# A change to a kernel

A Trainium2 kernel in Tile for eight cores. Each change is traced through the code before it is run; then its result is given, and at the end why.

## The inputs

From the reference program:

~~~python
D_MODEL = 1024
BATCH = 1
SEQ = 1024
DEPTH = 1
FOURIER_GROUPS = 4
FOURIER_GROUP_DIM = 128
D_FOURIER = FOURIER_GROUPS * FOURIER_GROUP_DIM
D_CONV = D_MODEL
CONV_WIDTH = 3
N_BRANCHES = 2
D_IN_PROJ = D_FOURIER + 3 * D_CONV + N_BRANCHES * D_MODEL
N_EXPERTS = 16
EC_CAPACITY = 2
D_EXPERT = 2048
N_MOD = 6
RMS_EPS = 1e-6
kernel_name = "hybrid_fourier_shortconv_ecmoe_block"
_drawn_inputs = setup_float32
def setup_float32(seed: int = 0) -> dict:
    key = jax.random.key(0)
    ks = jax.random.split(key, 20)
    f32 = jnp.float32
    nrm = lambda k, shape, scale: (jax.random.normal(k, shape, f32) * scale).astype(f32)
    D = D_MODEL
    return {
        "x": nrm(ks[0], (BATCH, SEQ, D), 1.0),
        "c": nrm(ks[1], (BATCH, D), 1.0),
        "w_ada": nrm(ks[2], (DEPTH, D, N_MOD * D), 0.5 * D ** -0.5),
        "b_ada": nrm(ks[3], (DEPTH, N_MOD * D), 0.02),
        "g_norm_mix": 1.0 + nrm(ks[4], (DEPTH, D), 0.02),
        "w_in": nrm(ks[5], (DEPTH, D, D_IN_PROJ), D ** -0.5),
        "b_gate": nrm(ks[6], (DEPTH, N_BRANCHES * D), 0.02),
        "w_fourier": nrm(ks[7], (DEPTH, D_FOURIER, D), D_FOURIER ** -0.5),
        "w_conv": nrm(ks[8], (DEPTH, CONV_WIDTH, D_CONV), CONV_WIDTH ** -0.5),
        "w_conv_out": nrm(ks[9], (DEPTH, D_CONV, D), D_CONV ** -0.5),
        "w_o": nrm(ks[10], (DEPTH, D, D), D ** -0.5),
        "g_norm_moe": 1.0 + nrm(ks[11], (DEPTH, D), 0.02),
        "w_router": nrm(ks[12], (DEPTH, D, N_EXPERTS), D ** -0.5),
        "b_router": nrm(ks[13], (DEPTH, N_EXPERTS), 0.01),
        "w_gate_e": nrm(ks[14], (DEPTH, N_EXPERTS, D, D_EXPERT), D ** -0.5),
        "w_up_e": nrm(ks[15], (DEPTH, N_EXPERTS, D, D_EXPERT), D ** -0.5),
        "w_down_e": nrm(ks[16], (DEPTH, N_EXPERTS, D_EXPERT, D), D_EXPERT ** -0.5),
        "g_final": 1.0 + nrm(ks[17], (D,), 0.02),
    }
def setup_float32(seed=0):
    import zlib
    import numpy as np
    out = dict(_drawn_inputs(seed))
    spreads = {}
    factors = {'b_ada': 2.846,
     'g_norm_mix': 7.05,
     'b_gate': 8.0,
     'g_norm_moe': 53.294,
     'b_router': 64.0,
     'g_final': 8.56,
     'w_fourier': 3.914}
    for name, (base, spread) in spreads.items():
        noise = np.random.default_rng([zlib.crc32(name.encode()), seed]).standard_normal(out[name].shape)
        drawn = base * np.exp(spread * noise) if base else spread * noise
        out[name] = __import__('jax').numpy.asarray(drawn.astype(out[name].dtype))
    for name, factor in factors.items():
        out[name] = (out[name] * factor).astype(out[name].dtype)
    return out
def setup_inputs():
    return {k: jnp.asarray(v).astype(jnp.bfloat16) for k, v in setup_float32(0).items()}
~~~

## The kernel

This version passes the check below.

~~~python
import contextlib
import numpy as np
import ml_dtypes
import concourse.bass as bass
from concourse import mybir
from concourse.libnrt import PhysicalAddress
from concourse.replica_groups import get_dma_mask_from_physical, logical_to_physical_core_id
BF = mybir.dt.bfloat16
F16 = mybir.dt.float16
F32 = mybir.dt.float32
I32 = mybir.dt.int32
ALU = mybir.AluOpType
ACT = mybir.ActivationFunctionType
AX = mybir.AxisListType
G8 = [list(range(8))]
CORES = ("core_a", "core_b", "hbm")
OFF = {
    "wada": 0, "wfo": 0, "rfi": 8, "aT": 0, "P": 8,
    "xT": 12, "xh": 14, "junk": 16, "wco": 12, "yeB0": 12, "yeB1": 16, "yeB2": 20, "yeB3": 24, "yeB4": 26,
    "win": 28, "dft": 40, "h2a0": 28, "h2a1": 36, "yeA0": 28, "yeA1": 36, "y": 44,
    "wrow": 43, "hA": 48, "hB": 56, "ev0": 48, "ev1": 55, "fin": 64,
    "wo": 64,
    "sga": 80, "sgb": 82, "scv": 84, "sf": 86, "jk0": 80, "jk1": 82, "PT": 80, "pall": 84,
    "csb": 87, "cv": 91, "tcv": 96, "hf": 16, "ft": 24, "turn0": 43, "turn1": 45.25, "uu": 100, "u2": 102, "fcs": 103, "fcr": 105,
    "gm": 91, "zT": 87, "xr": 87, "h2": 89, "x1T": 93,
    "t1": 96, "t2": 100, "Pw": 100, "sil0": 87, "sil1": 89, "xe": 91,
    "xm": 107,
}
def input_shard_spec():
    return {
        "w_ada": (None, None, CORES),
        "b_ada": (None, CORES),
        "w_gate_e": (None, CORES, None, None),
        "w_up_e": (None, CORES, None, None),
        "w_down_e": (None, CORES, None, None),
    }
def _tables():
    bf = ml_dtypes.bfloat16
    s = np.arange(128, dtype=np.float64)[:, None]
    k = np.arange(260, dtype=np.float64)[None, :]
    dft = np.zeros((2, 128, 2, 260), np.float64)
    turn = np.zeros((2, 8))
    for half in range(2):
        th = 2 * np.pi * s * (2 * k + half) / 1024.0
        dft[half, :, 0] = np.cos(th) / 32
        dft[half, :, 1] = -np.sin(th) / 32
        ph = np.pi * (2 * np.arange(4) + half) / 4.0
        turn[half] = np.concatenate([np.cos(ph), np.sin(ph)])
    d = np.arange(128, dtype=np.float64)
    ph = 2 * np.pi * np.outer(d, d) / 128.0
    cst = np.zeros((128, 2, 128), np.float64)
    cst[:, 0] = np.cos(ph) / np.sqrt(128.0)
    cst[:, 1] = np.sin(ph) / np.sqrt(128.0)
    f = np.zeros((128, 27), np.float32)
    f[:, 18] = d
    f = np.stack([f] * 8)
    sel = np.zeros((8, 48, 2, 128), np.float64)
    for c in range(8):
        for e in range(2):
            for j in range(3):
                sel[c, 16 * j + 2 * c + e, e, :] = 1.0
        f[c, :, c % 2] = 1.0
        f[c, :, 19:27] = turn[c % 2]
        f[c, :, 16] = 1.0 if c % 2 == 0 else -1.0
        f[c, :, 17] = np.full(128, 7 - c, np.int32).view(np.float32)
    cst = cst.astype(bf)
    return (dft.astype(np.float16), cst, f, sel.astype(bf))
def kernel(tc, ins, outs):
    with tc.manual_schedule():
        _body(tc, ins, outs)
def _body(tc, ins, outs):
    nc = tc.nc
    pe, dve, act, pool_e, sp = nc.tensor, nc.vector, nc.scalar, nc.gpsimd, nc.sync
    out = outs[0]
    t_dft, t_cst, t_f, t_sel = _tables()
    d_dft = nc.inline_tensor(t_dft, name="k_dft")
    d_cst = nc.inline_tensor(t_cst, name="k_cst")
    d_f = nc.inline_tensor(t_f, name="k_f")
    d_sel = nc.inline_tensor(t_sel, name="k_sel")
    x = ins["x"][0]
    sync_dep = mybir.DependencyInfo(mybir.DependencyClass.Sync, mybir.DependencyReason.DATA)
    def after(inst, gate):
        tc.add_manual_dep(inst.ins, gate.ins.name, sync_dep, reason="pace")
    with contextlib.ExitStack() as es:
        keep = es.enter_context(tc.sbuf_pool(name="keep", bufs=1))
        pmm = es.enter_context(tc.psum_pool(name="pmm", bufs=1))
        psum = es.enter_context(tc.psum_pool(name="psum", bufs=1))
        rpool = es.enter_context(tc.sbuf_pool(name="rpool", bufs=1))
        wpool = es.enter_context(tc.sbuf_pool(name="wpool", bufs=1))
        def R(name, shape, dt):
            kb = OFF[name] if name in OFF else OFF[name.rstrip("0123456789")]
            return rpool.tile(shape, dt, name=name, offset=int(kb * 1024))
        def K(name, shape, dt):
            return keep.tile(shape, dt, name=name)
        n_mm = [0]
        def ps_mm(name):
            n_mm[0] += 1
            return pmm.tile([128, 512], F32, name=name, offset=(n_mm[0] % 4) * 2048)
        def ps_tp(name, dt=F16):
            return psum.tile([128, 8, 128], dt, name=name, tag="tp", bufs=2)
        def ps_sm(name):
            return psum.tile([128, 512], F32, name=name, tag="sm", bufs=2)
        ccol = K("ccol", [128, 8], BF)
        wada = R("wada", [128, 8, 768], BF)
        wa = ins["w_ada"][0].rearrange("(p k) n -> p k n", p=128)
        act.dma_start(out=ccol[:], in_=ins["c"][0, :].rearrange("(p k) -> p k", p=128))
        sp.dma_start(out=wada[:, 0:2, :], in_=wa[:, 0:2, :])
        pid = nc.partition_id()
        cst = K("cst", [128, 6, 128], BF)
        cst2 = K("cst2", [128, 3, 128], BF)
        ident, cosd, sind, tie0, iota = (cst[:, i, :] for i in range(5))
        tie1 = cst[:, 5, :].bitcast(F16)
        ones, id_16th, id_x16 = (cst2[:, i, :] for i in range(3))
        dve.memset(ones, 1.0)
        pool_e.affine_select(out=ident, in_=ones, pattern=[[1, 128]], compare_op=ALU.is_equal, fill=0.0, base=0, channel_multiplier=-1)
        pool_e.iota(iota, pattern=[[1, 128]], base=0, channel_multiplier=0, allow_small_or_imprecise_dtypes=True)
        wz = K("wz", [128, 512], BF)
        dve.memset(wz[:], 0.0)
        def warm(n, tag="tp"):
            ps = psum.tile([128, 512], F32, name="warm", tag=tag, bufs=2)
            for _ in range(n):
                pe.matmul(ps[:], wz[:, 0:128], wz[:], start=True, stop=True)
        marks = K("marks", [1, 8], F32)
        n_mark = [0]
        def mark():
            n_mark[0] += 1
            return pool_e.memset(marks[:, n_mark[0] - 1:n_mark[0]], 0.0)
        cf = K("cf", [128, 27], F32)
        sel = K("sel", [48, 2, 128], BF)
        sgn = cf[:, 16:17]
        blk = cf[:, 17:18].bitcast(I32)
        id16 = K("id16", [128, 128], F16)
        modc = K("modc", [128, 8, 6], F32)
        colr = K("colr", [128, 6], F32)
        rg = K("rg", [128, 8, 2, 128], F16)
        slr = K("slr", [128, 8, 2], F32)
        rc = K("rc", [128, 8, 128], F16)
        rf = K("rf", [128, 8, 64], BF)
        a2 = K("a2", [128, 1024], F16)
        b2 = K("b2", [128, 1024], F16)
        gf = K("gf", [128, 1024], F16)
        gfin = K("gfin", [128, 1024], BF)
        xhi = K("xhi", [128, 1024], F16)
        small = K("small", [128, 16], F32)
        mhalf = K("mhalf", [128, 1], F32)
        grow = K("grow", [8, 128], BF)
        vrow = K("vrow", [13, 128], BF)
        bada = K("bada", [6, 128], BF)
        gfrow = K("gfrow", [1, 1024], BF)
        wr = K("wr", [128, 8, 16], BF)
        br = K("br", [1, 16], BF)
        win = R("win", [128, 8, 768], BF)
        dft = R("dft", [128, 2, 2, 260], F16)
        xm = R("xm", [128, 1024], BF)
        wi = ins["w_in"][0].rearrange("(k p) n -> p k n", p=128)
        offs = {0: 512 + 2048, 1: 512, 2: None, 5: 512 + 1024}
        def load_win(j, ks=slice(0, 8)):
            o = offs[j]
            src = wi[:, :, bass.ds(pid * 128 + o, 128)] if o is not None else wi[:, :, bass.ds((pid // 2) * 128, 128)]
            return sp.dma_start(out=win[:, ks, j * 128:(j + 1) * 128], in_=src[:, ks, :])
        sp.dma_start(out=xm[:], in_=x[bass.ds(pid * 128, 128), :])
        for i in range(1, 4):
            sp.dma_start(out=wada[:, 2 * i:2 * i + 2, :], in_=wa[:, 2 * i:2 * i + 2, :])
        wrow = R("wrow", [8, 2048], BF)
        act.dma_start(out=wrow[:], in_=ins["w_router"][0].rearrange("(k p) e -> k (p e)", p=128))
        act.dma_start(out=cst[:, 1:3, :], in_=d_cst[:, :, :])
        act.dma_start(out=bada[:], in_=ins["b_ada"][0, :].rearrange("(j p) -> j p", j=6))
        load_win(0, slice(0, 7))
        pool_e.memset(mhalf[:], -0.5)
        pool_e.dma_start(out=cf[:], in_=d_f[bass.ds(pid, 1), :, :].rearrange("o p c -> p (o c)"))
        pool_e.dma_start(out=grow[:], in_=ins["g_norm_mix"][0, :].rearrange("(k p) -> k p", k=8))
        NW = 7
        order = []
        for e in range(2):
            for i in range(4):
                order += [(e, "g", i), (e, "u", i)]
            order += [(e, "d", i) for i in range(4)]
        place = ["W"] * 7 + [48, 56, 12, 20, 64, 72] + ["W"] * 7 + [64, 72] + ["W"] * 2
        chunks = {}
        loads = []
        def load_half(gate=None, quarter=None):
            j, h = divmod(len(loads), 2)
            e, kind, i = order[j]
            if h == 0 and quarter != 1:
                if place[j] == "W":
                    w = wpool.tile([128, 4096], BF, name=f"w{kind}{e}{i}", tag="w", bufs=NW)
                else:
                    w = rpool.tile([128, 4096], BF, name=f"w{kind}{e}{i}", offset=place[j] * 1024)
                chunks[e, kind, i] = w
            w = chunks[e, kind, i]
            dst = w[:].rearrange("p (k n) -> p k n", k=8)
            if kind == "d" and e and i >= 2:
                dst = w[:].rearrange("p (k n) -> p k n", k=16)[:, 8 * h:8 * h + 8, :]
                src = ins["w_down_e"][0, e, h * 1024:(h + 1) * 1024, 256 * i:256 * i + 256]
            elif kind == "d":
                n, kk = divmod(i, 2)
                dst = dst[:, 4 * h:4 * h + 4, :]
                src = ins["w_down_e"][0, e, kk * 1024 + h * 512:kk * 1024 + (h + 1) * 512, n * 512:(n + 1) * 512]
            else:
                dst = dst[:, :, h * 256:(h + 1) * 256]
                src = ins["w_gate_e" if kind == "g" else "w_up_e"][0, e, :, i * 512 + h * 256:i * 512 + (h + 1) * 256]
            src = src.rearrange("(k p) n -> p k n", p=128)
            if quarter is not None:
                dst, src = (a[:, 4 * quarter:4 * quarter + 4, :] for a in (dst, src))
            d = sp.dma_start(out=dst, in_=src)
            if gate is not None:
                after(d, gate)
            if len(loads) >= 4:
                after(d, loads[-4])
            if quarter != 0:
                loads.append(d)
        def load_chunk(gate=None):
            load_half(gate)
            load_half()
        hA = R("hA", [128, 8, 512], F16)
        hB = R("hB", [128, 8, 512], F16)
        hh = (hA, hB)
        cc_cm = tc.collective(replica_groups=G8, shared_outs=[modc[:], hA[:], hB[:], rg[:], rc[:], rf[:]], sems=9)
        cc = cc_cm.__enter__()
        sc = K("sc", [128, 8], F32)
        cT = K("cT", [128, 8], F16)
        ss = K("ss", [128, 4], F32)
        junk = R("junk", [128, 1024], BF)
        xh = R("xh", [128, 1024], F16)
        xT = R("xT", [128, 8, 128], F16)
        act.activation(sc[:], ccol[:], ACT.Sigmoid)
        dve.tensor_tensor(cT[:], sc[:], ccol[:], ALU.mult)
        act.activation(junk[:, 0:576], xm[:, 0:576], ACT.Square, accum_out=ss[:, 0:1])
        dve.scalar_tensor_tensor(junk[:, 576:1024], xm[:, 576:1024], 1.0, xm[:, 576:1024], ALU.mult, ALU.mult, accum_out=ss[:, 1:2])
        dve.tensor_copy(id16[:], ident)
        dve.tensor_tensor(ss[:, 2:3], ss[:, 0:1], ss[:, 1:2], ALU.add)
        dve.tensor_scalar(ss[:, 2:3], ss[:, 2:3], 1.0 / 1024, 1e-6, ALU.mult, ALU.add)
        pool_e.tensor_tensor(ss[:, 3:4], ss[:, 2:3], mhalf[:], ALU.pow)
        dve.tensor_scalar(xh[:], xm[:], ss[:, 3:4], None, ALU.mult)
        pr = ps_sm("pr")
        ptb = ps_sm("ptb")
        pbv = ptb[:].bitcast(BF)
        def matvec(ks):
            for k in ks:
                for j in range(6):
                    pe.matmul(pr[:, j:j + 1], wada[:, k, j * 128:(j + 1) * 128], cT[:, k:k + 1], start=(k == 0 and j == 0), stop=(k == 7 and j == 5))
        warm(9)
        pe.transpose(pbv[:, 0:6], bada[:], ident[0:6, 0:6])
        badaT = K("badaT", [128, 6], F32)
        dve.tensor_copy(badaT[:], pbv[:, 0:6])
        matvec((0, 1))
        warm(3)
        pt = ps_tp("pt_x")
        for k in range(8):
            pe.transpose(pt[:, k, :], xh[:, k * 128:(k + 1) * 128], id16[:])
        act.copy(xT[:, 0:4, :], pt[:, 0:4, :])
        dve.tensor_copy(xT[:, 4:8, :], pt[:, 4:8, :])
        def send_x(dst, k0, sem):
            inc = cc.remote_dma_broadcast_einops(dst, xT[:, k0:k0 + dst.shape[2] // 128, :].rearrange("p k t -> p (k t)"), remote_sem=sem, repeat="R p f -> S p R f")
            cc.wait_inc(sem, inc, acquire=[dst])
        send_x(hA[:, :, 0:256], 0, cc.sems[1])
        matvec((2, 3))
        warm(1)
        matvec((4, 5))
        warm(3)
        matvec((6, 7))
        dve.tensor_tensor(colr[:], pr[:, 0:6], badaT[:], ALU.add)
        inc = cc.remote_dma_broadcast_einops(modc[:], colr[:], remote_sem=cc.sems[0], repeat="R p f -> S p R f")
        cc.wait_inc(cc.sems[0], inc, acquire=[modc[:]])
        send_x(hA[:, :, 256:512], 2, cc.sems[7])
        send_x(hB[:, :, 0:256], 4, cc.sems[2])
        send_x(hB[:, :, 256:512], 6, cc.sems[8])
        mk = mark()
        after(load_win(0, slice(7, 8)), mk)
        load_win(1)
        sp.dma_start(out=vrow[8:11, :], in_=ins["w_conv"][0, :, bass.ds(pid * 128, 128)])
        sp.dma_start(out=vrow[0:8, :], in_=ins["g_norm_moe"][0, :].rearrange("(k p) -> k p", k=8))
        for h in range(2):
            sp.dma_start(out=vrow[11 + h:12 + h, :], in_=ins["b_gate"][0:1, bass.ds(pid * 256 + 128 * h, 128)])
        load_win(2)
        paced = []
        def load_paced(dst, src):
            d = sp.dma_start(out=dst, in_=src)
            if len(paced) >= 2:
                after(d, paced[-2])
            paced.append(d)
        sp.dma_start(out=dft[:, :, 0, :], in_=d_dft[bass.ds(pid % 2, 1), :, :, :].rearrange("o p c k -> p (o c) k"))
        load_win(5)
        paced.append(sp.dma_start(out=win[:, :, 384:640], in_=wi[:, :, bass.ds(pid * 256 + 3584, 256)]))
        wo = R("wo", [128, 8, 1024], BF)
        wfo = R("wfo", [128, 4, 1024], BF)
        for i in range(2):
            load_paced(wo[:, 4 * i:4 * i + 4, :], ins["w_o"][0, 512 * i:512 * (i + 1), :].rearrange("(k p) n -> p k n", p=128))
        sp.dma_start(out=br[:], in_=ins["b_router"][0:1, :])
        sp.dma_start(out=sel[:], in_=d_sel[bass.ds(pid, 1)].rearrange("o k e c -> k (o e) c"))
        sp.dma_start(out=gfrow[:], in_=ins["g_final"][:].rearrange("(o n) -> o n", o=1))
        ptg = ps_tp("pt_g", BF)
        pe.transpose(ptg[:, 0, 0:8], grow[:], ident[0:8, 0:8])
        gT = K("gT", [128, 8], F32)
        vT = K("vT", [128, 13], F32)
        wcol = K("wcol", [128, 3], F32)
        dve.tensor_copy(gT[:], ptg[:, 0, 0:8])
        for e in range(16):
            pe.transpose(ptg[:, 2, 8 * e:8 * e + 8], wrow[:].rearrange("k (p e) -> k p e", e=16)[:, :, e], ident[0:8, 0:8])
        warm(4)
        row = cf[:, 18:19]
        id512 = K("id512", [128, 128], BF)
        dve.tensor_scalar(id_16th, ident, 1.0 / 16, None, ALU.mult)
        dve.tensor_scalar(id_x16, ident, 16.0, None, ALU.mult)
        modf = modc[:].rearrange("p r j -> p (r j)")
        am = K("am", [128, 8], F32)
        dve.scalar_tensor_tensor(am[:], modf[:, 8:16], 1.0, gT[:], ALU.add, ALU.mult)
        def hv(k, lo=0, hi=8):
            return hh[k // 4][:, lo:hi, (k % 4) * 128:(k % 4 + 1) * 128]
        hf = R("hf", [128, 8, 4, 128], F16)
        for k in range(8):
            if k in (1, 5):
                act.activation(hv(k), hv(k), ACT.Identity, bias=modf[:, k:k + 1], scale=am[:, k:k + 1])
            else:
                dve.tensor_scalar(hv(k), hv(k), am[:, k:k + 1], modf[:, k:k + 1], ALU.mult, ALU.add)
        mod16 = K("mod16", [128, 56], F16)
        a2c = K("a2c", [128, 8], F32)
        r56 = K("r56", [56, 128], F16)
        ft = R("ft", [128, 512], F16)
        def fold(k):
            if k == 3:
                pool_e.tensor_scalar(ft[:].rearrange("p (t c) -> p t c", t=4), hv(k, 4, 8), sgn, None, ALU.mult)
                pool_e.tensor_tensor(hf[:, k, :, :], ft[:].rearrange("p (t c) -> p t c", t=4), hv(k, 0, 4), ALU.add)
            else:
                dve.scalar_tensor_tensor(hf[:, k, :, :], hv(k, 4, 8), sgn, hv(k, 0, 4), ALU.mult, ALU.add)
        def tok4(ap):
            return ap.rearrange("p (t c) -> p t c", t=4)
        def chan_part(j, ps, ks):
            for k in ks:
                for n in range(2):
                    pe.matmul(tok4(ps[n][:]), win[:, k, j * 128:(j + 1) * 128], hv(k, 4 * n, 4 * n + 4), start=(k == 0), stop=(k == 7))
        kA, kB = (0, 1, 2, 3), (4, 5, 6, 7)
        def chan(j, name):
            ps = [ps_mm(f"{name}{n}") for n in range(2)]
            chan_part(j, ps, kA + kB)
            return ps
        pc = [ps_mm(f"pc{n}") for n in range(2)]
        pv = [ps_mm(f"pv{n}") for n in range(2)]
        chan_part(0, pc, kA)
        chan_part(0, pc, kB[:2])
        warm(1)
        chan_part(0, pc, kB[2:])
        pe.transpose(ptg[:, 1, 0:13], vrow[:], ident[0:13, 0:13])
        chan_part(1, pv, kA + kB)
        for k in (0, 3, 1, 2):
            fold(k)
        dve.tensor_copy(vT[:], ptg[:, 1, 0:13])
        act.copy(wr[:], ptg[:, 2, :].rearrange("p (e k) -> p k e", k=8))
        dve.tensor_scalar(wcol[:], vT[:, 8:11], 2.0**-6, None, ALU.mult)
        dve.tensor_copy(mod16[:, 0:48], modf)
        dve.scalar_tensor_tensor(a2c[:], modf[:, 32:40], 1.0, vT[:, 0:8], ALU.add, ALU.mult)
        dve.tensor_copy(mod16[:, 48:56], a2c[:])
        for k in range(4, 8):
            fold(k)
        turned = [R(f"turn{i}", [128, 2, 260], F32) for i in range(2)]
        for i in range(2):
            for c in range(2):
                pool_e.tensor_tensor(turned[i][:, c, :].rearrange("p (j q) -> p j q", q=4), dft[:, c, 0, :].rearrange("p (j q) -> p j q", q=4), cf[:, 19 + 4 * i:23 + 4 * i].unsqueeze(1).to_broadcast([128, 65, 4]), ALU.mult)
        pool_e.tensor_tensor(dft[:, 0, 1, :], turned[0][:, 0, :], turned[1][:, 1, :], ALU.add)
        pool_e.tensor_tensor(dft[:, 1, 1, :], turned[0][:, 1, :], turned[1][:, 0, :], ALU.subtract)
        csb = R("csb", [128, 1024], F32)
        for n in range(2):
            act.copy(csb[:, n * 512:(n + 1) * 512], pc[n][:])
        cv = R("cv", [128, 1026], F32)
        dve.memset(cv[:, 0:1], 0.0)
        dve.memset(cv[:, 1025:1026], 0.0)
        for n in range(2):
            dve.tensor_tensor(cv[:, 1 + n * 512:513 + n * 512], pv[n][:], csb[:, n * 512:(n + 1) * 512], ALU.mult)
        tcv = R("tcv", [128, 1024], F32)
        def conv_step(i):
            if i == 0:
                dve.tensor_scalar(tcv[:], cv[:, 0:1024], wcol[:, 0:1], None, ALU.mult)
            else:
                dve.scalar_tensor_tensor(tcv[:], cv[:, i:1024 + i], wcol[:, i:i + 1], tcv[:], ALU.mult, ALU.add)
        uu = R("uu", [128, 4, 2, 128], BF)
        pt56 = ps_tp("pt56")
        pe.transpose(pt56[0:56, 0, :], mod16[:], id16[:])
        act.copy(r56[:], pt56[0:56, 0, :])
        pu = ps_sm("pu")[:].rearrange("p (t c) -> p t c", t=4)
        for t in (2, 3, 0, 1):
            for k in range(8):
                pe.matmul(pu[:, t, :], hf[:, k, t, :], win[:, k, 256:384], start=(k == 0), stop=(k == 7))
        u2 = R("u2", [128, 2, 128], F32)
        act.activation(u2[:], pu[:, 2:4, :], ACT.Copy, scale=cf[:, 0:1])
        act.activation(uu[:, 2, :, :], pu[:, 2:4, :], ACT.Copy, scale=cf[:, 1:2])
        act.activation(uu[:, 3, :, :], uu[:, 2, :, :], ACT.Copy, scale=-1.0)
        pool_e.tensor_scalar(tie0, iota, row, -(2.0**-120), ALU.is_lt, ALU.mult)
        pool_e.tensor_scalar(tie1, iota, row, 0.5, ALU.is_lt, ALU.subtract)
        pool_e.tensor_scalar(id512[:], ident, 512.0, None, ALU.mult)
        pool_e.tensor_tensor(tie1, tie1, id512[:], ALU.add)
        conv_step(0)
        conv_step(1)
        dve.tensor_tensor(uu[:, 0, :, :], pu[:, 0:2, :], u2[:], ALU.add)
        dve.tensor_tensor(uu[:, 1, :, :], pu[:, 0:2, :], u2[:], ALU.subtract)
        conv_step(2)
        wco = R("wco", [128, 8, 1024], BF)
        load_paced(wfo[:], ins["w_fourier"][0].rearrange("(k p) n -> p k n", p=128))
        for i in range(2):
            load_paced(wco[:, :, 512 * i:512 * (i + 1)], ins["w_conv_out"][0, :, 512 * i:512 * (i + 1)].rearrange("(k p) n -> p k n", p=128))
        def ps_wide(name):
            return psum.tile([128, 512], F32, name=name, tag="tp", bufs=2)
        def seg_bcast(b0, dst, halves=(0, 1), alloc=ps_sm, copy=(act.copy, act.copy)):
            for h in halves:
                ps = alloc(f"sb{b0}{h}")
                for m in range(4):
                    b = b0 + 4 * h + m
                    pe.matmul(ps[:, m * 128:(m + 1) * 128], id16[0:56, b:b + 1].to_broadcast([56, 128]), r56[:], start=True, stop=True)
                copy[h](dst[:, h * 512:(h + 1) * 512], ps[:])
        gm = R("gm", [128, 1024], F16)
        fcs = R("fcs", [128, 2, 257], BF)
        fcr = R("fcr", [128, 2, 257], BF)
        pfs = [ps_mm(f"pf{i}") for i in range(2)]
        pb = [ps_mm(f"pb{n}") for n in range(2)]
        chan_part(5, pb, kA)
        seg_bcast(16, gm)
        for i in range(2):
            pf = pfs[i]
            for odd in range(2):
                for st in range(2):
                    pe.matmul(pf[:, odd:257:2], uu[:, odd, st, :], dft[:, i, st, odd:257:2], start=(st == 0), stop=False)
                    pe.matmul(pf[:, odd:257:2], uu[:, 2 + (odd ^ i), st, :], dft[:, 1 - i, st, odd:257:2], start=False, stop=(st == 1))
            act.copy(fcs[:, i, :], pf[:, 0:257])
            act.activation(fcr[:, i, :], pf[:, 256::-1], ACT.Copy, scale=(-1.0 if i else 1.0))
        sga = R("sga", [128, 8, 128], F16)
        sgb = R("sgb", [128, 8, 128], F16)
        scv = R("scv", [128, 8, 128], F16)
        sf = R("sf", [128, 8, 64], BF)
        chan_part(5, pb, kB)
        scvf = scv[:].rearrange("p s f -> p (s f)")
        for n in range(2):
            dve.tensor_tensor(scvf[:, n * 512:(n + 1) * 512], pb[n][:], tcv[:, n * 512:(n + 1) * 512], ALU.mult)
        sff = sf[:].rearrange("p s f -> p (s f)")
        pf2 = ps_mm("pf2")
        pe.matmul(pf2[:, 0:256], cosd, fcs[:, 0, 0:256], start=True, stop=False)
        pe.matmul(pf2[:, 0:256], sind, fcs[:, 1, 0:256], start=False, stop=True)
        act.copy(sff[:, 0:256], pf2[:, 0:256])
        pf3 = ps_mm("pf3")
        pe.matmul(pf3[:, 0:257], cosd, fcr[:, 0, :], start=True, stop=False)
        pe.matmul(pf3[:, 0:257], sind, fcr[:, 1, :], start=False, stop=True)
        act.activation(sff[:, 256:512], pf3[:, 0:256], ACT.Copy, scale=cf[:, 0:1])
        dve.scalar_tensor_tensor(sff[:, 256:512], pf3[:, 1:257], cf[:, 1:2], sff[:, 256:512], ALU.mult, ALU.add)
        inc = cc.remote_dma_broadcast_einops(rc[:], scv[:], remote_sem=cc.sems[4], rearrange="R p S f -> S p R f")
        cc.wait_inc(cc.sems[4], inc, acquire=[rc[:]])
        inc = cc.remote_dma_broadcast_einops(rf[:], sf[:], remote_sem=cc.sems[3], rearrange="R p S f -> S p R f")
        cc.wait_inc(cc.sems[3], inc, acquire=[rf[:]])
        for k in range(8):
            dve.tensor_tensor(wo[:, k, :].bitcast(F16), wo[:, k, :], gm[:], ALU.mult)
        def gate(j, name, dst, recv, sem, bias):
            pg = chan(j, name)
            for n in range(2):
                act.activation(dst[:, 4 * n:4 * n + 4, :], tok4(pg[n][:]), ACT.Sigmoid, bias=bias)
            inc = cc.remote_dma_broadcast_einops(recv, dst[:], remote_sem=sem, rearrange="R p S f -> S p R f")
            cc.wait_inc(sem, inc, acquire=[recv])
        load_half(paced[-2])
        gate(3, "pga", sga, rg[:, :, 0, :], cc.sems[5], vT[:, 11:12])
        load_half(mark())
        gate(4, "pgb", sgb, rg[:, :, 1, :], cc.sems[6], vT[:, 12:13])
        cc_cm.__exit__(None, None, None)
        mk = mark()
        for j in range(9):
            load_half(mk if j == 0 else None)
        act.activation(small[:, 15:16], mhalf[:], ACT.Exp)
        rfi = R("rfi", [128, 4, 64, 2], BF)
        dve.tensor_copy(rfi[:], rf[:].rearrange("p (g h) j -> p g j h", h=2))
        sf16 = K("sf16", [128, 8], F16)
        a2w = K("a2w", [128, 8, 16], F16)
        rb = K("rb", [128, 16], F32)
        dve.tensor_copy(sf16[:], modf[:, 24:32])
        for k in range(8):
            dve.tensor_scalar(a2w[:, k, :], wr[:, k, :], a2c[:, k:k + 1], None, ALU.mult)
        t1 = R("t1", [128, 1024], F32)
        t2 = R("t2", [128, 1024], F32)
        zT = R("zT", [128, 8, 128], F16)
        t1v, t2v = (t[:].rearrange("p (m c) -> p m c", m=8) for t in (t1, t2))
        rgv = rg[:].rearrange("p r q c -> p (r q) c")
        pya = [ps_mm(f"pya{h}") for h in range(2)]
        pyb = [ps_mm(f"pyb{h}") for h in range(2)]
        for h in range(2):
            for m in range(4):
                for g in range(4):
                    c0 = (4 * h + m) * 128
                    pe.matmul(pya[h][:, m * 128:(m + 1) * 128], wfo[:, g, c0:c0 + 128], rfi[:, g, :, :].rearrange("p j h -> p (j h)"), start=(g == 0), stop=(g == 3))
            dve.scalar_tensor_tensor(t1v[:, 4 * h:4 * h + 4, :], tok4(pya[h][:]), 0.0625, rgv[:, 4 * h:4 * h + 4, :], ALU.mult, ALU.mult)
        for h in range(2):
            for m in range(4):
                for k in range(8):
                    c0 = (4 * h + m) * 128
                    pe.matmul(pyb[h][:, m * 128:(m + 1) * 128], wco[:, k, c0:c0 + 128], rc[:, k, :], start=(k == 0), stop=(k == 7))
            hs = slice(4 * h, 4 * h + 4)
            dve.scalar_tensor_tensor(t2v[:, hs, :], tok4(pyb[h][:]), 4.0, rgv[:, 8 + 4 * h:12 + 4 * h, :], ALU.mult, ALU.mult)
            dve.tensor_tensor(zT[:, hs, :], t1v[:, hs, :], t2v[:, hs, :], ALU.add)
        px = [ps_mm(f"px{m}") for m in range(2)]
        for m in range(2):
            pe.matmul(px[m][:], id_16th, xm[:, m * 512:(m + 1) * 512], start=True, stop=False)
        for kk in range(2):
            for m in range(2):
                for k in range(4 * kk, 4 * kk + 4):
                    pe.matmul(px[m][:], zT[:, k, :], wo[:, k, m * 512:(m + 1) * 512].bitcast(F16), start=False, stop=(k == 7))
        h2a = [R(f"h2a{n}", [128, 8, 512], F16) for n in range(2)]
        pall = R("pall", [48, 8, 128], BF)
        cc2_cm = tc.collective(replica_groups=G8, shared_outs=[t[:] for t in h2a] + [pall[:], slr[:]], sems=4)
        cc2 = cc2_cm.__enter__()
        x1T = R("x1T", [128, 8, 128], F16)
        ptx = [ps_tp("pt_x0"), ps_tp("pt_x1")]
        dve.tensor_copy(xhi[:, 0:512], px[0][:])
        act.copy(xhi[:, 512:1024], px[1][:])
        dve.scalar_tensor_tensor(t2[:, 0:512], xhi[:, 0:512], 1.0, xhi[:, 0:512], ALU.mult, ALU.mult, accum_out=small[:, 0:1])
        act.activation(t2[:, 512:1024], xhi[:, 512:1024], ACT.Square, accum_out=small[:, 1:2])
        for n in range(2):
            for k in range(4 * n, 4 * n + 4):
                pe.transpose(ptx[n][:, k, :], xhi[:, k * 128:(k + 1) * 128], id16[:])
            dve.tensor_copy(x1T[:, 4 * n:4 * n + 4, :], ptx[n][:, 4 * n:4 * n + 4, :])
        prb = ps_sm("prb")
        for k in range(8):
            pe.matmul(prb[:, 0:16], sf16[:, k:k + 1].to_broadcast([128, 128]), wr[:, k, :], start=(k == 0), stop=False)
        pe.matmul(prb[:, 0:16], ones[0:1, :], br[:], start=False, stop=True)
        act.copy(rb[:], prb[:, 0:16])
        dve.tensor_tensor(small[:, 2:3], small[:, 0:1], small[:, 1:2], ALU.add)
        dve.tensor_scalar(small[:, 2:3], small[:, 2:3], 0.25 / 256, 1e-6 / 256, ALU.mult, ALU.add)
        pool_e.tensor_tensor(small[:, 3:4], small[:, 2:3], mhalf[:], ALU.pow)
        pl = ps_sm("pl")
        for k in range(8):
            pe.matmul(pl[:, 0:16], x1T[:, k, :], a2w[:, k, :], start=(k == 0), stop=(k == 7))
        seg_bcast(48, a2, (0,), alloc=ps_mm, copy=(act.copy, dve.tensor_copy))
        r16s = small[:, 3:4]
        lg = K("lg", [128, 16], F32)
        dve.scalar_tensor_tensor(lg[:], pl[:, 0:16], r16s, rb[:], ALU.mult, ALU.add)
        nmx = small[:, 5:6]
        dve.tensor_reduce(nmx, lg[:], AX.X, ALU.max, negate=True)
        seg_bcast(48, a2, (1,), alloc=ps_mm, copy=(act.copy, dve.tensor_copy))
        ex = K("ex", [128, 16], F32)
        act.activation(ex[:], lg[:], ACT.Exp, bias=nmx, accum_out=small[:, 6:7])
        xr = R("xr", [128, 1024], F16)
        act.activation(xr[:, 0:512], px[0][:], ACT.Copy, scale=r16s)
        seg_bcast(24, b2, (0,), alloc=ps_wide)
        act.activation(xr[:, 512:1024], px[1][:], ACT.Copy, scale=r16s)
        seg_bcast(24, b2, (1,), alloc=ps_wide)
        warm(7, "sm")
        dve.reciprocal(small[:, 7:8], small[:, 6:7])
        dve.tensor_scalar(ex[:], ex[:], small[:, 7:8], 2.0**-55, ALU.mult, ALU.max)
        exi = ex[:].bitcast(I32)
        dve.tensor_scalar(exi, exi, 3, 1, ALU.logical_shift_left, ALU.logical_shift_right)
        dve.scalar_tensor_tensor(exi, exi, -8, blk.to_broadcast([128, 16]), ALU.bitwise_and, ALU.bitwise_or)
        pcs = K("pcs", [128, 48], BF)
        pr1 = K("pr1", [128, 16], F32)
        upper, upper1 = (t[:].bitcast(BF).rearrange("p (e two) -> p e two", two=2)[:, :, 1] for t in (ex, pr1))
        pool_e.tensor_copy(pcs[:, 0:16], upper)
        dve.tensor_tensor(pr1[:], ex[:], upper, ALU.subtract)
        pool_e.tensor_copy(pcs[:, 16:32], upper1)
        dve.tensor_tensor(pcs[:, 32:48], pr1[:], upper1, ALU.subtract)
        h2 = R("h2", [128, 1024], F16)
        dve.tensor_tensor(h2[:, 0:512], xr[:, 0:512], a2[:, 0:512], ALU.mult)
        ptp = ps_tp("pt_p", BF)
        pe.transpose(ptp[0:48, 0, :], pcs[:], ident)
        pT = K("pT", [48, 128], BF)
        dve.tensor_copy(pT[:], ptp[0:48, 0, :])
        inc = cc2.remote_dma_broadcast_einops(pall[:], pT[:], remote_sem=cc2.sems[0], repeat="R p f -> S p R f")
        cc2.wait_inc(cc2.sems[0], inc, acquire=[pall[:]])
        seg_bcast(40, gf)
        warm(3, "sm")
        for n in range(2):
            hs = slice(n * 512, (n + 1) * 512)
            if n:
                dve.tensor_tensor(h2[:, hs], xr[:, hs], a2[:, hs], ALU.mult)
            dve.tensor_tensor(h2[:, hs], h2[:, hs], b2[:, hs], ALU.add)
            inc = cc2.remote_dma_broadcast_einops(h2a[n][:], h2[:, hs], remote_sem=cc2.sems[(1, 3)[n]], repeat="R p f -> S p R f")
            cc2.wait_inc(cc2.sems[(1, 3)[n]], inc, acquire=[h2a[n][:]])
        mk = mark()
        nld = len(loads)
        while len(loads) < 26:
            load_half(mk if len(loads) == nld else None)
        pk = ps_sm("pk")
        for t in range(8):
            pe.matmul(pk[:, 2 * t:2 * t + 2], pall[:, t, :], sel[:, :, 0:1].rearrange("p e o -> p (e o)"), start=True, stop=True)
        kb = []
        for e in range(2):
            ps = pmm.tile([128, 2, 512], F32, name=f"kb{e}", offset=e * 4096)
            for n in range(2):
                pe.matmul(ps[:, n, :], sel[:, 0, :], pall[:, 4 * n:4 * n + 4, :].rearrange("p r c -> p (r c)"), start=True, stop=True)
            kb.append(ps[:].rearrange("p n (t c) -> p (n t) c", t=4))
        keyc = K("keyc", [128, 8, 2], F32)
        keyp = K("keyp", [128, 8, 2], F32)
        kv = K("kv", [128, 8, 2, 2], BF)
        ktmp = K("ktmp", [128, 8, 2], F32)
        slot = K("slot", [128, 8, 2], F32)
        sg = K("sg", [128, 8], F32)
        tc1 = K("tc1", [128, 8], F32)
        sh = K("sh", [128, 2, 8], F32)
        jk0 = R("jk0", [128, 1024], BF)
        jk1 = R("jk1", [128, 1024], BF)
        jkp = K("jkp", [128, 128], BF)
        P = R("P", [128, 2, 8, 128], BF)
        xe = R("xe", [128, 2, 8, 128], F16)
        val = K("val", [128, 2], F32)
        dve.tensor_copy(keyc[:].rearrange("p t e -> p (t e)"), pk[:, 0:16])
        def one_hot(eng, e, t):
            eng.tensor_scalar(P[:, e, t, :], iota, slot[:, t, e:e + 1], None, ALU.is_equal)
        def gather(pg, e, t, kh, last=7, first=None):
            for kk in range(4):
                pe.matmul(pg[kh][:, kk * 128:(kk + 1) * 128], h2a[kh][:, t, kk * 128:(kk + 1) * 128], P[:, e, t, :], start=(t == first and kk == 0), stop=(t == last and kk == 3))
        def filler(ps, n, start=False):
            for i in range(n):
                pe.matmul(ps[:], wz[:, 0:128], wz[:], start=(start and i == 0), stop=False)
        def gathered(pg, e):
            for kh in range(2):
                (dve.tensor_copy if kh else act.copy)(xe[:, e, 4 * kh:4 * kh + 4, :].rearrange("p k s -> p (k s)"), pg[kh][:])
        pg0 = [psum.tile([128, 512], F32, name=f"pg0{h}", tag="tp", bufs=2) for h in range(2)]
        filler(pg0[0], 1, start=True)
        filler(pg0[1], 5, start=True)
        k1 = []
        def k1_half(n):
            k1.append(ps_sm(f"k1{n}"))
            pe.matmul(k1[n][:], sel[:, 1, :], pall[:, 4 * n:4 * n + 4, :].rearrange("p r c -> p (r c)"), start=True, stop=True)
        signed = (0, 1, 3, 4, 6)
        full = (2, 5, 7)
        for t in signed:
            act.activation(jk1[:].rearrange("p (t c) -> p t c", t=8), kb[1], ACT.Sign, bias=keyc[:, t, 0:1], scale=-1.0, accum_out=sg[:, t:t + 1])
        act.activation(small[:, 14:15], mhalf[:], ACT.Silu)
        for t in range(8):
            if t in full:
                dve.scalar_tensor_tensor(jk0[:].rearrange("p (t c) -> p t c", t=8), kb[0], keyc[:, t, 0:1], cst[:, 3:4, :].to_broadcast([128, 8, 128]), ALU.subtract, ALU.is_gt, accum_out=slot[:, t, 0:1])
            else:
                dve.scalar_tensor_tensor(jkp[:], kb[0][:, t, :], keyc[:, t, 0:1], tie1, ALU.is_equal, ALU.mult, accum_out=tc1[:, t:t + 1])
            if t < 7:
                if t in signed:
                    pool_e.tensor_scalar(slot[:, t, 0:1], sg[:, t:t + 1], -0.5, tc1[:, t:t + 1], ALU.mult, ALU.add)
                if t < 5:
                    one_hot(pool_e, 0, t)
        for t in (5, 7, 6):
            one_hot(dve, 0, t)
        gather(pg0, 0, 0, 0)
        k1_half(0)
        gather(pg0, 0, 1, 0)
        k1_half(1)
        gather(pg0, 0, 2, 0)
        for t in range(3):
            gather(pg0, 0, t, 1)
        for t in (3, 5, 7, 4, 6):
            for kh in range(2):
                gather(pg0, 0, t, kh, last=6)
        gathered(pg0, 0)
        def second_ranks(t):
            for n in range(2):
                dve.scalar_tensor_tensor(jk0[:, 0:512].rearrange("p (t c) -> p t c", t=4), k1[n][:].rearrange("p (t c) -> p t c", t=4), keyc[:, t, 1:2], cst[:, 3:4, :].to_broadcast([128, 4, 128]), ALU.subtract, ALU.is_gt, accum_out=sh[:, n, t:t + 1])
            pool_e.tensor_tensor(slot[:, t, 1:2], sh[:, 0, t:t + 1], sh[:, 1, t:t + 1], ALU.add)
            one_hot(pool_e, 1, t)
        def share_slots():
            inc = cc2.remote_dma_broadcast_einops(slr[:], slot[:], remote_sem=cc2.sems[2], rearrange="R p S f -> S p R f")
            cc2.wait_inc(cc2.sems[2], inc, acquire=[slr[:]])
            cc2_cm.__exit__(None, None, None)
        for t in range(3):
            second_ranks(t)
        dve.tensor_scalar(keyp[:].bitcast(I32), keyc[:].bitcast(I32), -2**31, 2, ALU.bitwise_or, ALU.logical_shift_right)
        pool_e.tensor_copy(kv[:, :, :, 0], keyp[:])
        pool_e.tensor_tensor(ktmp[:], keyp[:], kv[:, :, :, 0], ALU.subtract)
        pool_e.tensor_copy(kv[:, :, :, 1], ktmp[:])
        def weights():
            pvl = ps_sm("pvl")
            for e in range(2):
                for t in range(8):
                    pe.matmul(pvl[:, 2 * e:2 * e + 2], P[:, e, t, :], kv[:, t, e, :], start=(t == 0), stop=(t == 7))
            dve.tensor_reduce(val[:], pvl[:, 0:4].rearrange("p (e c) -> p e c", e=2), AX.X, ALU.add)
        PT = R("PT", [128, 8, 2, 128], BF)
        def own_one_hots():
            Pw = R("Pw", [128, 8, 2, 128], BF)
            for r in range(8):
                for e in range(2):
                    dve.tensor_scalar(Pw[:, r, e, :], iota, slr[:, r, e:e + 1], None, ALU.is_equal)
            return Pw
        def own_transposes(Pw, h):
            pt = ps_tp(f"ptP{h}", BF)
            for r in range(4):
                for e in range(2):
                    pe.transpose(pt[:, 2 * r + e, :], Pw[:, 4 * h + r, e, :], ident)
            dve.tensor_copy(PT[:, 4 * h:4 * h + 4, :, :].rearrange("p r e c -> p (r e) c"), pt[:])
        y = R("y", [128, 2, 1024], BF)
        aT = {}
        def gate_up(e, i):
            wg = chunks[e, "g", i][:].rearrange("p (k n) -> p k n", k=8)
            wu = chunks[e, "u", i][:].rearrange("p (k n) -> p k n", k=8)
            pgu = [ps_mm(f"pgu{e}{i}{q}") for q in range(2)]
            for q, w in ((0, wg), (1, wu)):
                if e and i == 3 and q:
                    sum_start(0)
                for b in range(4):
                    bs = slice(b * 128, (b + 1) * 128)
                    for k in range(8):
                        pe.matmul(pgu[q][:, bs], w[:, k, bs], xe[:, e, k, :], start=(k == 0), stop=(k == 7))
            sil = R(f"sil{i % 2}", [128, 512], F32)
            act.activation(sil[:], pgu[0][:], ACT.Silu)
            dve.tensor_tensor(aT[e][:, 4 * i:4 * i + 4, :].rearrange("p b s -> p (b s)"), pgu[1][:], sil[:], ALU.mult)
            for _ in range(2):
                if len(loads) < 48:
                    load_chunk()
        def down_part(e, n, pd, kk):
            wd = chunks[e, "d", 2 * n + kk][:].rearrange("p (k n) -> p k n", k=8)
            for j in range(8):
                pe.matmul(pd[:], aT[e][:, 8 * kk + j, :], wd[:, j, :], start=(kk == 0 and j == 0), stop=(kk == 1 and j == 7))
        def down_cols(i, pd, js):
            wd = chunks[1, "d", i][:].rearrange("p (k n) -> p k n", k=16)
            for j in js:
                pe.matmul(pd[:, 0:256], aT[1][:, j, :], wd[:, j, :], start=(j == 0), stop=(j == 15))
        def scale_y(e, pd, c0, w, base=0):
            dve.scalar_tensor_tensor(y[:, e, c0:c0 + w], pd[:, c0 - base:c0 - base + w], val[:, e:e + 1], gf[:, c0:c0 + w], ALU.mult, ALU.mult)
        def send_y(e, c0, w, coll, sem, ye):
            inc = coll.remote_dma_broadcast_einops(ye[:], y[:, e, c0:c0 + w], remote_sem=sem, repeat="R p f -> S p R f")
            coll.wait_inc(sem, inc, acquire=[ye[:]])
        pieces = ((0, 256), (256, 256), (512, 256), (768, 128), (896, 128))
        pz = []
        bank = []
        def sum_start(i):
            c0, w = pieces[i]
            n, o = divmod(c0, 512)
            pz.append((ps_wide if i < 2 else ps_mm)(f"pz{i}")[:, 0:w])
            pe.matmul(pz[i], id_x16, xhi[:, c0:c0 + w], start=True, stop=False)
            for r in range(8):
                pe.matmul(pz[i], PT[:, r, 0, :], yeA[n][:, r, o:o + w], start=False, stop=False)
        for e in range(2):
            aT[e] = R(f"aT{e}", [128, 16, 128], BF)
            for i in range(4):
                gate_up(e, i)
                if e == 0 and i < 3:
                    for t in ((3, 4), (5, 6), (7,))[i]:
                        second_ranks(t)
                if e == 0 and i == 2:
                    share_slots()
                if e == 0 and i == 3:
                    weights()
                if e == 1 and i < 2:
                    ps = ps_sm(f"pgf{i}")
                    pe.matmul(ps[:], ones[0:1, :], gfrow[:, i * 512:(i + 1) * 512], start=True, stop=True)
                    act.copy(gfin[:, i * 512:(i + 1) * 512], ps[:])
                if e == 1 and i == 1:
                    own_transposes(Pw, 0)
                if e == 1 and i == 2:
                    own_transposes(Pw, 1)
                if e == 1 and i == 0:
                    Pw = own_one_hots()
            if e == 0:
                pg1 = [ps_mm(f"pg1{h}") for h in range(2)]
                for kh in range(2):
                    for t in range(8):
                        gather(pg1, 1, t, kh, first=0)
                gathered(pg1, 1)
                yeA = [R(f"yeA{n}", [128, 8, 512], BF) for n in range(2)]
                cc3_cm = tc.collective(replica_groups=G8, shared_outs=[t[:] for t in yeA], sems=2)
                cc3 = cc3_cm.__enter__()
            if e == 1:
                sum_start(1)
            pd = [ps_sm(f"pd{e}{n}") for n in range(2 + e)]
            if e == 0:
                for n in range(2):
                    for kk in range(2):
                        down_part(e, n, pd[n], kk)
                    scale_y(e, pd[n], n * 512, 512, n * 512)
                    send_y(e, n * 512, 512, cc3, cc3.sems[n], yeA[n])
                cc3_cm.__exit__(None, None, None)
                while len(loads) < 48:
                    load_chunk()
                yeB = [R(f"yeB{n}", [128, 8, w], BF) for n, (_, w) in enumerate(pieces)]
                rnall = K("rnall", [128, 8], F32)
                ev0 = R("ev0", [128, 8, 448], BF)
                ev1 = R("ev1", [128, 8, 576], BF)
                pool_e.memset(ev1[:, 1:8, :], 0.0)
                cc4_cm = tc.collective(replica_groups=G8, shared_outs=[t[:] for t in yeB] + [ev0[:], ev1[:], rnall[:]], sems=10)
                cc4 = cc4_cm.__enter__()
            else:
                def pieces_out(base, pd, which):
                    for i in which:
                        c0, w = pieces[i]
                        scale_y(e, pd, c0, w, base)
                        send_y(e, c0, w, cc4, cc4.sems[i], yeB[i])
                for kk in range(2):
                    down_part(e, 0, pd[0], kk)
                pieces_out(0, pd[0], (0, 1))
                sum_start(2)
                down_cols(2, pd[1], range(16))
                pieces_out(512, pd[1], (2,))
                sum_start(3)
                down_cols(3, pd[2], range(16))
                pieces_out(768, pd[2], (3, 4))
        tg = R("t1", [128, 1024], BF)
        sq = R("t2", [128, 1024], F32)
        act.activation(small[:, 13:14], wz[:, 0:1], ACT.Sqrt)
        def send_tg(n):
            dst = ev0[:, :, (0, 256)[n]:(256, 448)[n]]
            inc = cc4.remote_dma_broadcast_einops(dst, tg[:, (0, 256)[n]:(256, 448)[n]], remote_sem=cc4.sems[(5, 9)[n]], repeat="R p f -> S p R f")
            cc4.wait_inc(cc4.sems[(5, 9)[n]], inc, acquire=[dst])
        def weighted(i):
            c0, w = pieces[i]
            dve.tensor_tensor(tg[:, c0:c0 + w], pz[i], gfin[:, c0:c0 + w], ALU.mult)
        for i, (c0, w) in enumerate(pieces):
            for r in range(8):
                pe.matmul(pz[i], PT[:, r, 1, :], yeB[i][:, r, :], start=False, stop=(r == 7))
            if i == 0:
                sum_start(4)
            if i < 2:
                weighted(i)
            act.activation(sq[:, c0:c0 + w], pz[i], ACT.Square, accum_out=small[:, 8 + i:9 + i])
            if i == 2:
                weighted(2)
                dve.tensor_reduce(ss[:, 0:1], small[:, 8:11], AX.X, ALU.add)
                dve.tensor_scalar(ss[:, 0:1], ss[:, 0:1], 1.0 / 1024, 1e-6, ALU.mult, ALU.add)
            if i == 3:
                weighted(3)
                dve.scalar_tensor_tensor(ss[:, 0:1], small[:, 11:12], 1.0 / 1024, ss[:, 0:1], ALU.mult, ALU.add)
            if i < 2:
                send_tg(i)
        act.activation(ss[:, 1:2], small[:, 12:13], ACT.Sqrt, bias=ss[:, 0:1], scale=1.0 / 1024)
        weighted(4)
        dve.reciprocal(ss[:, 2:3], ss[:, 1:2])
        inc = cc4.remote_dma_broadcast_einops(rnall[:], ss[:, 2:3], remote_sem=cc4.sems[6], repeat="R p f -> S p (R f)")
        cc4.wait_inc(cc4.sems[6], inc, acquire=[rnall[:]])
        for arm in tc.SwitchCoreId([mybir.EngineType.Pool], n=128):
            rank = arm.logical % 8
            base = arm.logical - rank
            def phys(r):
                return logical_to_physical_core_id(base + r, arm.node_id_4, trn_type="TRN2")
            if rank:
                to = PhysicalAddress.from_phys(phys(0))
                mask = get_dma_mask_from_physical(arm.pa.phys, phys(0))
            else:
                total = sum(bin(get_dma_mask_from_physical(phys(r), phys(0))).count("1") for r in range(1, 8))
            for i, (c0, c1) in enumerate(((448, 768), (768, 1024))):
                if rank:
                    cc4.remote_dma(ev1[:, rank, c0 - 448:c1 - 448], tg[:, c0:c1], remote_sem=cc4.sems[7 + i], pid=to.pnc, routing_id=to.rid, dma_engine_mask=mask)
                else:
                    cc4.wait_inc(cc4.sems[7 + i], total, acquire=[ev1[:, 1:8, c0 - 448:c1 - 448]])
        cc4_cm.__exit__(None, None, None)
        fin = R("fin", [128, 8, 1024], BF)
        outv = out[0].rearrange("(r p) f -> p r f", r=8)
        cuts = (0, 448, 768, 1024)
        for h in range(3):
            cs = slice(cuts[h], cuts[h + 1])
            for r in range(8):
                src = ev0[:, r, :] if h == 0 else (ev1[:, r, cuts[h] - 448:cuts[h + 1] - 448] if r else tg[:, cs])
                if r in (2, 5):
                    act.activation(fin[:, r, cs], src, ACT.Copy, scale=rnall[:, r:r + 1])
                else:
                    dve.tensor_scalar(fin[:, r, cs], src, rnall[:, r:r + 1], None, ALU.mult)
        for arm in tc.SwitchCoreId([mybir.EngineType.SP], n=128):
            if arm.logical % 8:
                continue
            for h in range(3):
                cs = slice(cuts[h], cuts[h + 1])
                for r0, r1 in ((0, 1), (1, 3), (3, 5), (5, 8)) if h == 0 else ((0, 2), (2, 5), (5, 8)) if h == 1 else ((0, 4), (4, 8)):
                    sp.dma_start(out=outv[:, r0:r1, cs], in_=fin[:, r0:r1, cs])
~~~

## The check

Each version is built for the chip and then run in the instruction-level simulator with its race detector on. The run must end, and the outputs must be finite and agree with the reference within bounds. A version can fail by a data race, a semaphore race, a deadlock, NaN or inf, wrong values, a read of memory that it has not written, or a refusal by the build. The simulator fills memory that was never written with NaN and refuses most reads of bytes that still belong to an earlier tile. Tile gives a tile its slot at its first write; tiles of one tag take their slots in the order in which the code first writes them, while other ready work may be reordered; a deadlock over slots is found when the kernel is built. The race detector takes semaphore waits and drains, with what follows from them, as order. Queue order serves between TensorE's matmuls and transposes, except in the row-tile case below; on another engine it does not order a compute instruction's write after an earlier compute instruction's read, whatever the distance. It also counts as data races, when nothing orders them, two engines on one PSUM bank and 32-partition quadrant, reads included; two matmuls from different row tiles of one tiling mode into one bank and quadrant; and two Pool instructions in which different Q7 cores both read or both write the same 16 partitions, the cores being counted from each operand's start partition. A wait on an engine's compute instruction covers its earlier compute instructions. Most reads of SBUF or PSUM bytes last written under another tensor's name are refused, padding included.

## Change 1, to the kernel above

~~~diff
--- before.py
+++ after.py
@@ -18,7 +18,7 @@
     "wada": 0, "wfo": 0, "rfi": 8, "aT": 0, "P": 8,
     "xT": 12, "xh": 14, "junk": 16, "wco": 12, "yeB0": 12, "yeB1": 16, "yeB2": 20, "yeB3": 24, "yeB4": 26,
     "win": 28, "dft": 40, "h2a0": 28, "h2a1": 36, "yeA0": 28, "yeA1": 36, "y": 44,
-    "wrow": 43, "hA": 48, "hB": 56, "ev0": 48, "ev1": 55, "fin": 64,
+    "wrow": 43, "hA": 48, "hB": 56, "ev0": 48, "ev1": 54, "fin": 64,
     "wo": 64,
     "sga": 80, "sgb": 82, "scv": 84, "sf": 86, "jk0": 80, "jk1": 82, "PT": 80, "pall": 84,
     "csb": 87, "cv": 91, "tcv": 96, "hf": 16, "ft": 24, "turn0": 43, "turn1": 45.25, "uu": 100, "u2": 102, "fcs": 103, "fcr": 105,
@@ -759,8 +759,8 @@
                     load_chunk()
                 yeB = [R(f"yeB{n}", [128, 8, w], BF) for n, (_, w) in enumerate(pieces)]
                 rnall = K("rnall", [128, 8], F32)
-                ev0 = R("ev0", [128, 8, 448], BF)
-                ev1 = R("ev1", [128, 8, 576], BF)
+                ev0 = R("ev0", [128, 8, 384], BF)
+                ev1 = R("ev1", [128, 8, 640], BF)
                 pool_e.memset(ev1[:, 1:8, :], 0.0)
                 cc4_cm = tc.collective(replica_groups=G8, shared_outs=[t[:] for t in yeB] + [ev0[:], ev1[:], rnall[:]], sems=10)
                 cc4 = cc4_cm.__enter__()
@@ -783,8 +783,8 @@
         sq = R("t2", [128, 1024], F32)
         act.activation(small[:, 13:14], wz[:, 0:1], ACT.Sqrt)
         def send_tg(n):
-            dst = ev0[:, :, (0, 256)[n]:(256, 448)[n]]
-            inc = cc4.remote_dma_broadcast_einops(dst, tg[:, (0, 256)[n]:(256, 448)[n]], remote_sem=cc4.sems[(5, 9)[n]], repeat="R p f -> S p R f")
+            dst = ev0[:, :, (0, 256)[n]:(256, 384)[n]]
+            inc = cc4.remote_dma_broadcast_einops(dst, tg[:, (0, 256)[n]:(256, 384)[n]], remote_sem=cc4.sems[(5, 9)[n]], repeat="R p f -> S p R f")
             cc4.wait_inc(cc4.sems[(5, 9)[n]], inc, acquire=[dst])
         def weighted(i):
             c0, w = pieces[i]
@@ -821,19 +821,19 @@
                 mask = get_dma_mask_from_physical(arm.pa.phys, phys(0))
             else:
                 total = sum(bin(get_dma_mask_from_physical(phys(r), phys(0))).count("1") for r in range(1, 8))
-            for i, (c0, c1) in enumerate(((448, 768), (768, 1024))):
+            for i, (c0, c1) in enumerate(((384, 704), (704, 1024))):
                 if rank:
-                    cc4.remote_dma(ev1[:, rank, c0 - 448:c1 - 448], tg[:, c0:c1], remote_sem=cc4.sems[7 + i], pid=to.pnc, routing_id=to.rid, dma_engine_mask=mask)
+                    cc4.remote_dma(ev1[:, rank, c0 - 384:c1 - 384], tg[:, c0:c1], remote_sem=cc4.sems[7 + i], pid=to.pnc, routing_id=to.rid, dma_engine_mask=mask)
                 else:
-                    cc4.wait_inc(cc4.sems[7 + i], total, acquire=[ev1[:, 1:8, c0 - 448:c1 - 448]])
+                    cc4.wait_inc(cc4.sems[7 + i], total, acquire=[ev1[:, 1:8, c0 - 384:c1 - 384]])
         cc4_cm.__exit__(None, None, None)
         fin = R("fin", [128, 8, 1024], BF)
         outv = out[0].rearrange("(r p) f -> p r f", r=8)
-        cuts = (0, 448, 768, 1024)
+        cuts = (0, 384, 704, 1024)
         for h in range(3):
             cs = slice(cuts[h], cuts[h + 1])
             for r in range(8):
-                src = ev0[:, r, :] if h == 0 else (ev1[:, r, cuts[h] - 448:cuts[h + 1] - 448] if r else tg[:, cs])
+                src = ev0[:, r, :] if h == 0 else (ev1[:, r, cuts[h] - 384:cuts[h + 1] - 384] if r else tg[:, cs])
                 if r in (2, 5):
                     act.activation(fin[:, r, cs], src, ACT.Copy, scale=rnall[:, r:r + 1])
                 else:
~~~

### Trace

1. The diff, hunk by hunk.
- `OFF`: `ev1` moves from 55 to 54 KiB; `ev0` stays at 48 and `fin` at 64.
- Allocation: `ev0` goes from `[128, 8, 448]` to `[128, 8, 384]`, `ev1` from `[128, 8, 576]` to `[128, 8, 640]`, both BF. The Pool memset of `ev1[:, 1:8, :]` grows with it.
- `send_tg`: the second broadcast ends at column 384. It uses semaphores 5 and 9 of `cc4`.
- The `SwitchCoreId` loop: pieces become (384, 704) and (704, 1024), and the base subtracted becomes 384. It uses semaphores 7 and 8.
- `cuts` and `src`: the final scaling and the output DMAs cut at 384 and 704.

2. Bytes. `ev0` takes 8 × 384 × 2 = 6144 B per partition, so it spans 48 to 54 KiB. `ev1` takes 8 × 640 × 2 = 10240 B, so it spans 54 to 64 KiB. `fin` takes 8 × 1024 × 2 = 16384 B, 64 to 80. Below, `y` takes 4096 B at 44 and ends at 48. The three neighbours touch without overlapping. The sum of the two tiles stays 16 KiB, so the pool does not grow.

3. Earlier owners of 48 to 64 KiB. `hA` and `hB` (8 KiB each) are followed by the expert chunks that `place` puts there. Indices 7 and 8 of `order` are (0,"u",3) at 48 to 56 and (0,"d",0) at 56 to 64. No later entry of `place` returns to 48 or 56: the rest are 12, 20, 64, 72, seven "W", 64, 72, two "W".
Does `ev1` now depend on a tile it did not meet before? It began at 55, already inside the (0,"u",3) chunk, and it begins at 54 inside the same one. Its owners are unchanged. What changes is the memset's footprint: row 1 starts at 54 + 1.25 = 55.25 KiB, where it used to start at 56.125. So the memset now overwrites bytes of the (0,"u",3) chunk itself, 55.25 to 56.

4. Are the readers of that chunk finished when the memset runs? The readers are the matmuls of `gate_up(0, 3)`, traced before `down_part(0, 0, ...)`, which reads the other overlapped chunk. The memset is traced after both down parts, and Tile tracks write-after-read and slot release against all accessors. The memset waits on TensorE work that waits on nothing from it: the e = 0 down matmuls need `aT`, chunks already loading and `pd`. No cycle arises, and the wait on the later down matmul covers the earlier gate matmuls. The extra 0.75 KiB is ordered.

5. Could a peer's remote write land on a core that still uses 48 to 54 as weights, or before its memset? `ev0[:]` and `ev1[:]` are listed in `shared_outs` of `cc4`, which is entered after the memset: `cc4_cm = tc.collective(... + [ev0[:], ev1[:], rnall[:]], sems=10)`. Both tiles are listed whole, so the new bytes 54 to 55 are covered by the entry just as the others are. The bytes changed hands from `ev0` to `ev1` within the same list.

6. `send_tg` by numbers. n = 0: `dst = ev0[:, :, 0:256]`, source `tg[:, 0:256]`. n = 1: `ev0[:, :, 256:384]`, source `tg[:, 256:384]`, 128 columns on both sides. `repeat="R p f -> S p R f"` gives 8 slots of 128, matching `dst`. `tg[:, 0:256]` is written by `weighted(0)`, since pieces[0] is (0, 256). `weighted(1)` writes 256 to 512, so 256:384 is written before its send at i = 1. The wait uses the returned `inc`, so the width does not enter a hand-written count. Together the two sends fill all 384 columns of all eight rows on every core, so `ev0` holds no unwritten column.
Is a 256-byte row too small? `pT` goes out as 128 BF columns, and `yeB3` and `yeB4` receive 128-wide pieces by the same call. The Trainium skill's DMA page makes transfers under 512 B slow, not illegal.

7. The Pool switch. i = 0: rank 1 to 7 writes `ev1[:, rank, 0:320]` from `tg[:, 384:704]`. i = 1: `ev1[:, rank, 320:640]` from `tg[:, 704:1024]`. Widths are 320 on both sides, and the last index 640 equals the row length. Core 0 acquires `ev1[:, 1:8, 0:320]` and then `320:640`, the same ranges.
Who writes the sources? 384:704 lies in `weighted(1)` (256 to 512) and `weighted(2)` (512 to 768). 704:1024 lies in `weighted(2)`, `weighted(3)` (768 to 896) and `weighted(4)` (896 to 1024). All five are traced before the switch: 0 and 1 under `if i < 2`, 2 and 3 in their branches, 4 after the loop.
A suspicion: the second transfer no longer begins at a piece border, so it has three producers, and the first has two. All the producers are DVE instructions on `tg`, and Tile's dependencies are by access range, so each send waits for its last one. Column 704 needs `weighted(2)`, which the first transfer already awaited.

8. Semaphore totals. `total` sums the one bits of `get_dma_mask_from_physical(phys(r), phys(0))` over r = 1 to 7, and each sender passes a mask for the same pair, with core 0 as the destination. Neither depends on the column range. A 320-column transfer is the width that the old first piece (448 to 768) had, so the second piece at 320 where it was 256 brings no new shape. Semaphores 7 and 8 stay one per piece. The counts stand.

9. The final scaling. h = 0: `cs` = 0:384, `src = ev0[:, r, :]` of width 384. h = 1: `cs` = 384:704, `src = ev1[:, r, 0:320]` or `tg[:, 384:704]` for r = 0. h = 2: `cs` = 704:1024, `src = ev1[:, r, 320:640]` or `tg[:, 704:1024]`. Every width agrees with the `fin` slice, and the cuts cover 0 to 1024 without gap or overlap.
On cores other than 0, `ev1` rows 1 to 7 hold the memset zeros across all 640 columns. Row 0 is never written, and never read either, because r = 0 selects `tg`. On core 0 the rows hold the received data under the name `ev1`, acquired in step 7. Those values are finite, and only core 0 stores.

10. Operands and outputs. `ev1[:, 1:8, :]` starts at byte 1280 of the tile, a multiple of the 2-byte element, and Pool writes SBUF only. The DVE and ACT reads start at even bytes (640 B into a row for h = 2), which satisfies the alignment rule on the Trainium skill's SBUF page. The output DMAs still cover rows 0 to 8 for each h: (0,1),(1,3),(3,5),(5,8), then (0,2),(2,5),(5,8), then (0,4),(4,8). They use `cs` on both sides. No 448 or 768 from the old cuts remains in the changed places; the 768 in `pieces` is the piece border, a separate matter.

11. Weighing. The riskiest new access is the memset reaching into the (0,"u",3) chunk at 55.25 to 56 KiB, and it closes on the tracked release of that chunk, whose last reader is the TensorE work of `gate_up(0, 3)`. The next is the second send with its producers across three pieces, closed by the trace order of `weighted(2)` to `weighted(4)` before the switch. Shapes, indices, spans and counts agree throughout, and the arithmetic per element is unchanged. The forecast is that the version passes.

Verdict before the run: it passes the check (chance of passing: 95 in 100).

### Result

The version passed the check.

## Why change 1 passed

A near version deadlocked:

~~~text
concourse.bass_interp.DeadlockException: Deadlock detected!
Tile fin_2291 (needed by I-2294, InstActivation from kernel.py::838) is waiting for a slot of tag 'offset=65536 bytes=16384 bufs=1 align_bytes=32' of pool 'rpool' (bufs=1); live tiles on the bytes of that tag's free slots: ev1_1530.
If tiles on the same bytes must be live at the same time, give one of them other bytes, for example with offset= or a larger ring window.
Core 0, ins I-2293, InstTensorScalarPtr from kernel.py::840 deadlocked waiting for instruction I-2292, InstTensorScalarPtr from kernel.py::840 to start in instruction I-2293
[cut]
~~~

From that version to this one:

~~~diff
--- before.py
+++ after.py
@@ -19,5 +19,5 @@
     "xT": 12, "xh": 14, "junk": 16, "wco": 12, "yeB0": 12, "yeB1": 16, "yeB2": 20, "yeB3": 24, "yeB4": 26,
     "win": 28, "dft": 40, "h2a0": 28, "h2a1": 36, "yeA0": 28, "yeA1": 36, "y": 44,
-    "wrow": 43, "hA": 48, "hB": 56, "ev0": 48, "ev1": 55, "fin": 64,
+    "wrow": 43, "hA": 48, "hB": 56, "ev0": 48, "ev1": 54, "fin": 64,
     "wo": 64,
     "sga": 80, "sgb": 82, "scv": 84, "sf": 86, "jk0": 80, "jk1": 82, "PT": 80, "pall": 84,
~~~

The easiest place to break is the border at 64 KiB, where `ev1` meets `fin`. `ev1 = R("ev1", [128, 8, 640], BF)` takes 8 × 640 × 2 = 10240 B, that is 10 KiB. With `"ev1": 54` it spans 54 to 64 KiB. `ev0` takes 8 × 384 × 2 = 6144 B and spans 48 to 54, and `fin` begins at 64. The three touch and none overlap.

The near version kept `"ev1": 55` with the same 10 KiB, so `ev1` reached 65 KiB and lay on the first 1 KiB of `fin`. Its message says so: `fin_2291` waits for `offset=65536 bytes=16384`, which is 64 KiB, and the live tile on those bytes is `ev1_1530`. `fin` can only get its slot when `ev1` is released, yet the last reads of `ev1` are the scalings for h = 1 and h = 2, which write `fin`. Each waits for the other. The OFF line is the only difference between the two versions.

The deciding rule is from the message: tiles on the same bytes must not be live at the same time. Tile finds this while building, so no program of the near version exists to reach a chip. The passing version was run in the simulator only; on a chip it is not run.

The trace in hindsight. The forecast was right. Step 2 decided it: it summed `ev0` to 54 KiB, `ev1` to 64 and `fin` from 64, and found no overlap, the very border that the near version crossed. Step 11 ranked the memset over 55.25 to 56 KiB as the riskiest access; it was sound, and the pass shows no fault there. The result also settles the doubts of steps 4 to 9 for the simulator: the memset over the `(0,"u",3)` chunk, the 128-column send, the second transfer with its three producers, and the counts on `cc4.sems[7 + i]`. No step rested on left-out lines.

To carry over. When columns move from one hand-placed tile to its neighbour, recompute both end bytes against the offsets on either side. Where they would overlap a later tile that is written from the earlier one's last reads, the slot wait can never end.
